# A change to a kernel

A Trainium2 kernel in raw Bass. Each change is traced through the code before it is run; then its result is given, and at the end why.

## The inputs

From the reference program:

~~~python
D_MODEL = 2048
BATCH = 1
SEQ = 256
DEPTH = 2
N_MIXERS = 4
HEAD_DIM = 128
N_HEADS = D_MODEL // HEAD_DIM
N_KV_HEADS = 4
GROUP = N_HEADS // N_KV_HEADS
INNER = N_HEADS * HEAD_DIM
KV_WIDTH = N_KV_HEADS * HEAD_DIM
IDX_HEADS = 16
IDX_DIM = 64
DSA_TOPK = 256
MOBA_BLOCK = 256
MOBA_TOPK = 3
RET_HEADS = 8
RET_QK_DIM = D_MODEL // RET_HEADS
RET_V_DIM = 2 * RET_QK_DIM
RET_INNER = RET_HEADS * RET_V_DIM
RET_CHUNK = 128
Q_BLOCK = 128
ROPE_THETA = 10000.0
EPS = 1e-6
NEG = -1e30
A_WIDTHS = (INNER, KV_WIDTH, KV_WIDTH, INNER, IDX_HEADS * IDX_DIM, IDX_DIM, IDX_HEADS)
B_WIDTHS = (INNER, KV_WIDTH, KV_WIDTH, INNER)
C_WIDTHS = (RET_HEADS * RET_QK_DIM, RET_HEADS * RET_QK_DIM, RET_INNER, RET_INNER)
D_WIDTHS = (INNER, INNER, INNER, INNER, N_HEADS)
DEPTH_2 = 1
NSA_HEADS = 8
NSA_KV_HEADS = 2
NSA_GROUP = NSA_HEADS // NSA_KV_HEADS
NSA_DIM = NSA_HEADS * HEAD_DIM
NSA_KV_DIM = NSA_KV_HEADS * HEAD_DIM
CMP_BLOCK = 32
CMP_STRIDE = 16
SEL_BLOCK = 64
SEL_TOPK = 16
def setup_inputs(seed=0):
    out = dict(first_inputs(seed))
    for name, value in second_inputs(seed + 1).items():
        if name != "x":
            out[name + "_2"] = value
    return out
def setup_inputs(seed=0):
    import zlib
    import numpy as np
    out = dict(_drawn_inputs(seed))
    spreads = {}
    factors = {'a_norm': 2.769,
     'a_q_norm': 8.0,
     'a_k_norm': 8.0,
     'b_norm': 8.0,
     'b_q_norm': 8.0,
     'b_k_norm': 8.0,
     'norm1_w_2': 17.15,
     'dn_norm_w_2': 60.224,
     'cmp_pe_k_2': 200.0,
     'cmp_pe_v_2': 200.0,
     'norm2_w_2': 31.648,
     'norm_f_w_2': 21.952,
     'cmp_w1_k_2': 14.158,
     'cmp_w2_k_2': 14.779,
     'cmp_w1_v_2': 4.279,
     'cmp_w2_v_2': 3.425}
    for name, (base, spread) in spreads.items():
        noise = np.random.default_rng([zlib.crc32(name.encode()), seed]).standard_normal(out[name].shape)
        drawn = base * np.exp(spread * noise) if base else spread * noise
        out[name] = __import__('jax').numpy.asarray(drawn.astype(out[name].dtype))
    for name, factor in factors.items():
        out[name] = (out[name] * factor).astype(out[name].dtype)
    return out
~~~

## The kernel

This version passes the check below. Parts that the changes do not touch are left out, as marked.

~~~python
from collections import namedtuple
from contextlib import ExitStack
import itertools
import numpy as np
import concourse.bass as bass
from concourse import mybir
F32 = mybir.dt.float32
F32R = mybir.dt.float32r
U16 = mybir.dt.uint16
ALU = mybir.AluOpType
ACT = mybir.ActivationFunctionType
AX = mybir.AxisListType
# ... lines 13 to 34 left out
BY_DMA = {key: range(NC_D) for key in ("go.a", "x.b", "go.b", "x.c", "mx.c", "x.d")} | {"h0.d": range(4), "h1.d": range(4), "h2.d": range(2)}
# ... lines 36 to 103 left out
    def did(self, name, *key, by=1):
        sem, line = self.sem(name), SEMAPHORE_OF.get(name, name)
        self.count[line] += by
        assert (name,) + key not in self.value, (name, key)
        self.value[(name,) + key] = self.count[line]
        return sem, by
    def at(self, name, *key):
        sem = self.sem(name)
        if self.told is None:
            return sem, 1
        return sem, self.told[(name,) + key]
Chunk = namedtuple("Chunk", "name first quads parts width row0 k0 xs fresh taker tiles")
def weight_plan():
    chunks, at = [], 0
    def add(name, parts, taker, quads=4, row0=0, k0=0, xs="X", fresh=None, tiles=QK):
        nonlocal at
        chunks.append(Chunk(name, at, quads, parts, sum(p[2] for p in parts), row0, k0, xs, fresh, taker, tiles))
        at += quads
    one = lambda w, col, width=CH: [(w, col, width)]
    for l in "ab":
        w, o, x = l + "_w_in", l + "_w_out", "x." + l
        if l == "a":
            add("a.i0", one(w, INDEX_COL), "act", fresh=x)
            add("a.i1", one(w, INDEX_COL + CH), "act")
            add("a.kw", one(w, INDEX_COL + IH * ID, ID + IH), "act", quads=1, tiles=D // P)
        add(l + ".k", one(w, 2048), "act", fresh=x if l == "b" else None)
        add(l + ".v", one(w, 2560), "act")
        for g in range(NKV):
            add(f"{l}.q{g}", one(w, g * CH), "act")
        for g in range(NKV):
            add(f"{l}.g{g}", one(w, 3072 + g * CH), "act")
        for c in range(NC_D):
            add(f"{l}.o{c}", one(o, c * CH), "dve", fresh="go." + l if c == 0 else None)
    w = "w_in_2"
    for i in range(2):
        for n, c in (("q", 0), ("k", 1), ("v", 2)):
            add(f"c.{n}{i}", one(w, DN_COL + c * DH * HD + i * CH), "act", fresh="x.c" if n + str(i) == "q0" else None)
            if n + str(i) == "q0":
                add("c.nar", [(w, GATE_COL, 3 * N2), (w, AB_COL, 2 * DH)], "act", quads=1, tiles=D // P)
    for i in range(2):
        add(f"c.z{i}", one(w, Z_COL + i * CH), "act")
    for i in range(3):
        add(f"c.kv{i}", one(w, KV_COL + i * CH), "act")
    for i in range(2):
        add(f"c.nq{i}", one(w, Q_COL + i * CH), "act")
    for i in range(8):
        add(f"c.mg{i}", one(w, MERGE_COL + i * CH), "act")
    for c in range(NC_D):
        add(f"c.un{c}", one("w_up_nsa_2", c * CH), "dve", quads=2, fresh="on.c" if c == 0 else None)
        add(f"c.ud{c}", one("w_up_dn_2", c * CH), "dve", quads=2, k0=8, fresh="od.c" if c == 0 else None)
    for c in range(NC_D):
        add(f"c.o{c}", one("w_o_2", c * CH), "dve", fresh="mx.c" if c == 0 else None)
    done = 0
    for p, n in enumerate(FF_PARTS):
        for j in range(done, done + n):
            add(f"d.g{j}", one("w_ffn_gate_2", j * CH), "act", fresh="x.d" if j == 0 else None)
            add(f"d.u{j}", one("w_ffn_up_2", j * CH), "dve")
        for c in range(NC_D):
            add(f"d.p{p}c{c}", one("w_ffn_down_2", c * CH), "dve", quads=n, row0=done * CH, xs="H", fresh=f"h{p}.d" if c == 0 else None)
        done += n
    return chunks
def side_plan(chunks):
    by = {c.name: c for c in chunks}
    starts = {}
    def begin(visit, *task):
        starts.setdefault(visit, []).append(task)
    first = lambda n: 4 * by[n].first
    after = lambda n: 4 * (by[n].first + by[n].quads)
    begin(0, "second_turn")
    for c in range(2, NC_D):
        begin(4 * c - 6, "turn", "x.a", c)
    for c in range(NC_D):
        begin(8 + c, "squares", "a", c)
    begin(11, "roots", "a")
    begin(12, "tables", "a")
    begin(after("a.i0"), "index_rope", 0)
    begin(after("a.i1"), "index_rope", 1)
    begin(after("a.kw") + 1, "narrow", "a.kw")
    begin(after("a.kw") + 4, "index")
    for l in "ab":
        begin(after(l + ".k"), "keys", l)
# ... lines 185 to 193 stand in the diff
        if l == "a":
            begin(after("a.g0"), "tables", "b")
    for before, l in (("a", "b"), ("b", "c"), ("c", "d")):
        for c in range(NC_D):
            begin(after(f"{before}.o{c}"), "squares", l, c)
        for c in range(3):
            begin(after(f"{before}.o{c}") + 1, "halves", "x." + l, c)
            begin(first(before + ".o3") + 4 * (c + 1), "joined", "x." + l, c)
        begin(after(before + ".o3"), "halves", "x." + l, 3)
        begin(after(before + ".o3") + 1, "roots", l)
        begin(after(before + ".o3") + 7, "joined", "x." + l, 3)
    begin(after("c.nar") + 1, "narrow", "c.nar")
    begin(after("c.nar") + 4, "dn_gates")
    for c, n in enumerate("qkv"):
        for s in range(2):
            begin(after(f"c.{n}0") + 9 + 4 * s, "dn_conv", 0, s, c)
            begin(after("c.v1") + 5 + 4 * (2 * c + s), "dn_conv", 1, s, c)
    for s in range(2):
        begin(after("c.k0") + 13 + 4 * s, "dn_norms", 0, s)
        begin(after("c.v1") + 17 + 4 * s, "dn_norms", 1, s)
    for i, c in RAW_BY_DMA:
        begin(after(f"c.{'qkv'[c]}{i}") + 2, "dn_raw", i, c)
    begin(after("c.v0") + 18, "dn", 0)
    begin(after("c.v1") + 32, "dn", 1)
    begin(after("c.kv0") + 24, "dn_out")
    begin(after("c.kv0") + 26, "compress_turn")
    for i in range(3):
        begin(after(f"c.kv{i}") + 1, "nsa_rope", 2 * i)
    begin(after("c.kv2") + 7, "nsa_keys")
    begin(after("c.kv2") + 5, "compress", 0)
    begin(after("c.kv2") + 22, "compress", 1)
    begin(after("c.kv2") + 33, "compressed")
    for g in range(2):
        begin(after(f"c.nq{g}"), "nsa_queries", g)
        begin(after("c.nq1") + 6 + 50 * g, "nsa_attend", g)
    for c in range(2):
        begin(first("c.mg7") + 4 * (c + 1), "turn", "on.c", c)
        begin(first("c.mg7") + 4 * (c + 3), "turn", "od.c", c)
    begin(after("c.mg7"), "merge_gates")
    for c in range(NC_D):
        begin(after(f"c.ud{c}"), "mixed", c)
    for c in range(3):
        begin(after(f"c.ud{c}") + 2, "halves", "mx.c", c)
        begin(first("c.un3") + 4 * (c + 1), "joined", "mx.c", c)
    begin(after("c.ud3") + 1, "halves", "mx.c", 3)
    begin(after("c.ud3") + 8, "joined", "mx.c", 3)
    done = 0
    for p, n in enumerate(FF_PARTS):
        for j in range(n):
            if j in BY_DMA[f"h{p}.d"]:
                begin(after(f"d.u{done + j}") + 1, "halves", f"h{p}.d", j)
                begin(after(f"d.u{done + j}") + 8, "joined", f"h{p}.d", j)
            else:
                begin(after(f"d.u{done + j}") + 1, "turn", f"h{p}.d", j)
        done += n
    for c in range(NC_D - 1):
        begin(after(f"d.p2c{c}"), "squares", "f", c)
        begin(after(f"d.p2c{c}") + 3, "gained", c)
    return starts
def tiles_of(buffer, ch, half):
    mine = buffer[:, half * HK:(half + 1) * HK, :]
    if ch.tiles == QK:
        return mine[:, :, 0:ch.width]
    n = ch.tiles // 2
    return mine.rearrange("p k n -> p (k n)")[:, 0:n * ch.width].rearrange("p (k n) -> p k n", k=n)
def sides_of(tasks, starts, visit, live):
    for name, *args in starts.get(visit, ()):
        if name in tasks:
            live.append(tasks[name](*args))
    for g in list(live):
        if next(g, "over") == "over":
            live.remove(g)
def memory(nc, ctx):
    M = Names()
    sb = lambda name, shape, dt=F32: ctx.enter_context(nc.sbuf_tensor(name, shape, dt))[tuple(slice(0, n) for n in shape)]
    M.X = sb("X", [P, TB, D])
    XH, XL = sb("XH", [P, D // P, T], F32R), sb("XL", [P, D // P, T], F32R)
    M.W = [sb(f"W{i}", [P, QK, CH]) for i in range(4)]
    M.WH = [sb(f"WH{i}", [P, QK, CH], F32R) for i in range(2)]
    M.WL = [sb(f"WL{i}", [P, QK, CH], F32R) for i in range(2)]
    bank = lambda name: ctx.enter_context(nc.psum_tensor(name, [P, CH], F32))
    M.ACC = [bank(f"ACC{t}") for t in range(TB)]
    M.TP = [bank(f"TP{i}") for i in range(2)]
    M.banks = ctx.enter_context(nc.psum_tensor("SCPV", [P, 4, CH], F32))[:, :, :]
    M.SC, M.PV = [M.banks[:, i, :] for i in range(2)], [M.banks[:, 2 + i, :] for i in range(2)]
    M.consts = sb("consts", [P, CONST_COLS])
    c = lambda n: M.consts[:, CONST_AT[n][0]:CONST_AT[n][1]]
    by_block = lambda n: c(n).rearrange("p (t w) -> p t w", t=TB)
    M.ident, M.causal = c("identity"), c("causal")
    M.cos, M.sin, M.cos_i, M.sin_i = by_block("cos"), by_block("sin"), by_block("cos_index"), by_block("sin_index")
    M.gains = sb("gains", [P, 4, D // P])
    M.ss, M.rs = sb("sums_of_squares", [P, 5, NC_D, TB]), sb("reciprocal_roots", [P, 5, TB])
    M.sq8, M.NM, M.SUM = sb("head_squares", [P, 16]), sb("maxima", [P, GRP, TB]), sb("denominators", [P, GRP, TB])
    M.rq = [sb(f"query_roots{g}", [P, TB, GRP]) for g in range(2)]
    M.small = sb("small_tables", [P, 8, TB * DH])
    M.NAR = sb("narrow", [P, TB, NAR])
    M.dn_norms, roots = sb("delta_norms", [P, 2, 8]), sb("root_steps", [P, 116])
    M.root_of, M.root_room, n = {}, {}, 0
    for name, size in dict(norm=TB, keys=8, queries=8, dn0=8, dn1=8, dn_out=16).items():
        M.root_of[name], M.root_room[name], n = roots[:, n:n + size], roots[:, n + size:n + 2 * size], n + 2 * size
    early = ExitStack()
    A = early.enter_context(nc.sbuf_tensor("arena", [P, 22720], F32))
    def cut(at, *shape):
# ... lines 297 to 302 left out
        return flat if len(shape) == 1 else flat.rearrange(f"p ({' '.join(names)}) -> p {' '.join(names)}", **dict(zip(names, shape)))
    M.G = [cut(1024 * i, TB, CH) for i in range(2)]
    M.QI, M.QIT = cut(0, TB, IH * ID), cut(2048, IH // 2, T)
    M.K, M.KT, M.V, M.Q = cut(4096, TB, CH), cut(5120, NKV, T), cut(6144, TB, CH), cut(7168, TB, D)
    M.TM, M.SQ = cut(11264, 2 * CH), cut(12288, 2 * CH)
    own_att = lambda at: (cut(at, GRP, T), [cut(at + 1024 + 384 * i, 3 * P) for i in range(2)], [cut(at + 1792 + 384 * i, 3 * P) for i in range(2)],
                          [cut(at + 2560 + 384 * i, 3 * P) for i in range(2)])
    M.att = own_att(13312)
    M.REL, M.SCORE, M.MASK = [cut(16640 + 384 * i, 3 * P) for i in range(4)], cut(18176, 3 * P), cut(18560, 3 * P)
    M.NT = {"a.kw": cut(6144, T), "c.nar": cut(12288, T)}
    M.KW, M.KI, M.WI, M.KIT, M.TOP = cut(18944, TB, ID + IH), cut(21200, TB, 2, 2 * ID), cut(19360, TB, IH), cut(21712, 2, T), cut(19648, TB, 8)
    M.tables = cut(19664, 4, TB, HD)
    M.QKG = cut(20688, 2, 2, HD)
    M.YT = [cut(1024 * c, HQ, T) for c in range(3)]
    M.m4 = []
    for spare in (12288, 9216):
        room = [3072 + 512 * n for n in range(12)] + [spare + 512 * n for n in range(5)]
        m, own = {}, lambda n: cut(room[n], HQ, P)
# ... lines 321 to 324 left out
        for n, at in dict(TB=room[11], PB=room[11] + 256, LB=room[16], MB=room[16] + 256, SB=room[10]).items():
            m[n] = cut(at, TB, HQ, BK)
        M.m4.append(m)
    M.dn_squares = cut(9216, TB, DH * HD)
    M.RAW = [cut(9216 + 1024 * c, TB, CH) for c in range(3)]
    M.RAW_TURNED = [cut(9216 + 1024 * c, QK, T) for c in range(3)]
    M.RAW_HALVES = cut(17408, 1024).bitcast(U16).rearrange("p (u t w) -> p u t w", u=2, t=TB)
    M.RAW_CROSSED = cut(18432, 1024).bitcast(U16).rearrange("p (n q) -> p n q", q=P)
    M.KV = cut(12288, TB, 6 * 2 * HD)
    M.OD, M.ZG = cut(15360, TB, DH * HD), cut(17408, TB, DH * HD)
    dn = {}
    at = 19456
    for n, size in dict(ones=P, tri=P, lower=P, levels=2 * P, blocks=P, small=6 * BK, conv=24 * 4, dt=DH, alog=DH).items():
        dn[n], at = cut(at, size), at + size
    M.dn, M.dn_consts = dn, cut(19456, 6 * P + 6 * BK)
    M.TM3 = cut(20848, 1024)
    M.MG0, M.MG1 = cut(0, TB, D), cut(9216, TB, D)
    M.HT, M.quarters = [cut(i * HD, HD) for i in range(2)], cut(2 * HD, 2 * NC2)
    M.W1, M.BL = cut(4096, 32, HD), cut(8192, 32, PADC)
    M.att3 = own_att(4096)
    M.BD, M.CP, M.CPT = cut(7424, 2, HQ, HD), cut(8448, TB, P), cut(8704, TB, P)
    M.Q2, M.KC = cut(9216, TB, N2 * HD), cut(11264, 4, T)
    M.ON = cut(17408, TB, N2 * HD)
    M.KS, M.KCT, M.GV4 = cut(19456, 4, T), cut(20480, 2 * PADC), cut(20544, 2 * P)
    M.CW, M.MC, M.NG = cut(21872, 2, HD + 32), cut(22192, TB * HQ * PADC + HQ + TB), cut(22454, HD)
    M.H1, M.GB = [cut(22582 + 30 * j, 2 * NC2) for j in range(2)], cut(22642, 3, TB, N2)
    M.GBS, M.CS = cut(22690, TB, HQ), cut(22698, TB * HQ)
    M.PROBS, M.PROBS_TURNED = cut(13312 + 1792, 6 * P), cut(13312 + 2560, 6 * P)
    M.PROB_HALVES = cut(16640, 6 * P).bitcast(U16).rearrange("p (u w) -> p u w", u=2)
    M.PROBS_CROSSED = cut(16640 + 6 * P, 6 * P).bitcast(U16).rearrange("p (n q) -> p n q", q=P)
# ... lines 355 to 358 left out
    M.SG, M.H = SG, H
    HH, HL = sb("HH", [P, D // P, T], F32R), sb("HL", [P, D // P, T], F32R)
    M.NF = sb("final_gain", [P, D])
# ... lines 362 to 365 left out
    M.HALVES = {l: r[0].bitcast(U16).rearrange("p (u t w) -> p u t w", u=2, t=TB) for l, r in rooms.items()}
    M.CROSSED = {l: r[1].bitcast(U16).rearrange("p (n q) -> p n q", q=P) for l, r in rooms.items()}
    M.JOINED = {"go": [cut(at, QK, T) for at in (4096, 11264, 12288, 4096)], "x": [cut(at, QK, T) for at in (16640, 11264, 13312, 14336)],
                "mx": [cut(at, QK, T) for at in (4096, 5120, 6144, 4096)], "x.d": [cut(at, QK, T) for at in (5120, 6144, 4096, 5120)],
                "h": [late[2].rearrange("p (k q) -> p k q", k=QK)] * 4}
    M.hi, M.lo = {"X": XH, "H": HH}, {"X": XL, "H": HL}
    return M
def sp_program(K):
    nc, M, a, at, did = K.nc, K.M, K.a, K.at, K.did
    sp = nc.sync
    def cross(key, c):
        own, crossed = M.HALVES[K.room(key)], M.CROSSED[K.room(key)]
# ... lines 378 to 390 left out
    for visit in sorted(K.starts):
        for name, *args in K.starts[visit]:
            if name == "halves":
# ... lines 394 to 396 left out
            if name == "attend":
# ... lines 398 to 433 left out
def pe_program(K):
    nc, M, at, did = K.nc, K.M, K.at, K.did
# ... lines 436 to 441 left out
    def turn(key, c):
# ... lines 443 to 454 left out
    def keys(l):
# ... lines 456 to 506 left out
        return (M.att if l in "ab" else M.att3)[2]
    def attend(l, g):
# ... lines 509 to 533 left out
    def index():
# ... lines 535 to 561 left out
    def dn_gates():
        for _ in range(5):
            yield
        G, ones = M.small[:, 1, :], M.dn
        pe.wait_ge(*at("dn_rates"))
        wait_empty("TP0")
        MM(TP[0][:, 0:TB * DH], M.dn["tri"], G, start=True, stop=True)
        MM(TP[0][:, TB * DH:2 * TB * DH], M.dn["ones"], G, start=True, stop=True).then_inc(*did("dn_summed"))
        emptied["TP0"] = ("dn_sums_taken",)
        yield
    def dn_conv(i, s, c):
# ... lines 573 to 575 left out
        pe.wait_ge(*at("acc_taken_act", f"c.{'qkv'[c]}{i}", 1))
# ... lines 577 to 823 left out
    tasks = dict(turn=turn, keys=keys, attend=attend, index=index, dn_gates=dn_gates, dn_conv=dn_conv, dn_norms=dn_norms, dn=dn,
# ... lines 825 to 828 left out
    for _ in turn("x.a", 0):
# ... lines 830 to 832 left out
    def second_turn():
        yield from turn("x.a", 1)
    def narrow(name):
        w = K.width_of[name]
        pe.wait_ge(*at("acc_taken_act", name, 0))
# ... lines 838 to 843 left out
    tasks["narrow"], tasks["second_turn"] = narrow, second_turn
    live, visit, taken = [], 0, [None] * TB
    for ch in K.chunks:
        hi, lo = M.hi[ch.xs], M.lo[ch.xs]
        if ch.tiles != QK:
            n, out = ch.first, M.ACC[0][0:ch.width, 0:T]
            pe.wait_ge(*at(*taken[0], 0))
            for part in range(4):
# ... lines 852 to 860 left out
                sides_of(tasks, K.starts, visit, live)
                visit += 1
            taken[0] = ("acc_taken_act", ch.name)
            continue
        if ch is K.chunks[-1]:
            for t in range(TB):
                for q, half in itertools.product(range(ch.quads), range(QK // HK)):
# ... lines 868 to 880 left out
                    sides_of(tasks, K.starts, visit, live)
                    visit += 1
            continue
        for q in range(ch.quads):
            n, last = ch.first + q, q == ch.quads - 1
            WH, WL = M.WH[K.pair(n)], M.WL[K.pair(n)]
            for half in range(QK // HK):
# ... lines 888 to 890 left out
                for t in range(TB):
# ... lines 892 to 901 left out
                    sides_of(tasks, K.starts, visit, live)
# ... lines 903 to 905 left out
def act_program(K):
    nc, M, a, at, did = K.nc, K.M, K.a, K.at, K.did
    act = nc.scalar
    held = [None]
    def table_of(func):
# ... lines 911 to 914 left out
        elif func in (ACT.Silu, ACT.Sigmoid, ACT.Gelu_apprx_tanh):
# ... lines 916 to 918 left out
    def A(out, in_, func, **how):
        table_of(func)
        return nc.scalar.activation(out, in_, func, **how)
# ... lines 922 to 924 left out
    def turn(key, c):
# ... lines 926 to 935 left out
    def halves(key, c):
        src, ready = K.turned[key]
        own, crossed, x = M.HALVES[K.room(key)], M.CROSSED[K.room(key)], src(c).bitcast(U16).rearrange("p t (w u) -> p t w u", u=2)
# ... lines 939 to 945 left out
        if key[:2] == "go" and c in (1, 2):
            act.wait_ge(*at("queries_roped", key[3], NKV - 1))
        A(K.joined(key, c, 0), crossed[:, 0:TB * QK, :].rearrange("p (t k) q -> p k t q", t=TB), ACT.Copy).then_inc(*did("low_joined", key, c))
        yield
    def joined(key, c):
        gain, hi, k = K.gain_of(key), M.hi[K.xs_of(key)], K.k0_of(key) + QK * c
        whole = K.joined(key, c)
# ... lines 953 to 963 left out
    def squares(l, c):
        i = "abcdf".index(l)
# ... lines 966 to 978 left out
    def roots(l):
        i = "abcdf".index(l)
# ... lines 981 to 985 left out
    def keys(l):
        act.wait_ge(*at("acc_taken_act", l + ".k", 1))
# ... lines 988 to 991 left out
        A(M.sq8[:, 0:8], M.root_of["keys"], ACT.Ln).then_inc(*did("key_logs", l))
# ... lines 993 to 1000 left out
    def queries(l, g):
        act.wait_ge(*at("acc_taken_act", f"{l}.q{g}", 1))
# ... lines 1003 to 1007 left out
        A(rq, M.root_of["queries"], ACT.Ln).then_inc(*did("query_logs", l, g))
        act.wait_ge(*at("query_logs", l, g))
        A(rq, rq, ACT.Exp, scale=-0.5).then_inc(*did("query_root_estimates", l, g))
# ... lines 1011 to 1035 left out
    def attend(l, g):
# ... lines 1037 to 1060 left out
    def index():
# ... lines 1062 to 1075 left out
    def dn_gates():
        E1, G, GC, GL, EKD, EG = (M.small[:, n, :] for n in (4, 1, 0, 3, 6, 5))
        B = M.small[:, 2, :].rearrange("p (t h) -> p t h", t=TB)
# ... lines 1079 to 1081 left out
        A(E1, G, ACT.Abs).then_inc(*did("dn_rates_abs"))
        act.wait_ge(*at("dn_rates_abs"))
        A(E1, E1, ACT.Exp, scale=-1.0).then_inc(*did("dn_rates_exp"))
# ... lines 1085 to 1108 left out
    def dn_conv(i, s, c):
        for _ in range(3):
            yield
        table_of(ACT.Silu)
        act.wait_ge(*at("dn_convolved", i, s, c))
        y = M.YT[c][:, s * PH:(s + 1) * PH, :]
        A(flat(y), flat(y), ACT.Silu).then_inc(*did("dn_activated", i, s, c))
# ... lines 1116 to 1127 left out
        A(norms, norms, ACT.Exp, scale=-0.5).then_inc(*did("dn_norm_estimates", i, s))
# ... lines 1129 to 1172 left out
        yield
        yield
        yield
        for level in range(1, BLOCK_LEVELS):
            block_taken(level)
            if level == 1:
                decay_taken(1)
            yield
            yield
        yield
        for level in range(BLOCK_LEVELS, LEVELS):
            for t in range(TB):
                level_taken(t, level)
                yield
        new_values(0)
        yield
        outputs_taken(0)
        yield
        yield
        new_values(1)
        yield
        outputs_taken(1)
        yield
    def dn_out():
        for i in range(2):
            act.wait_ge(*at("dn_outputs_taken", i, 1))
        A(K.dn_out_room, M.OD, ACT.Square).then_inc(*did("dn_out_squared"))
        yield
        yield
        yield
        act.wait_ge(*at("dn_out_squares"))
        A(M.sq8, M.root_of["dn_out"], ACT.Ln).then_inc(*did("dn_out_logs"))
        act.wait_ge(*at("dn_out_logs"))
        A(M.sq8, M.sq8, ACT.Exp, scale=-0.5).then_inc(*did("dn_out_roots"))
        yield
    def compress_turn():
        yield
        for n in range(2):
            act.wait_ge(*at("compress_transposed", n))
            A(M.KC[:, 2 * n:2 * n + 2, :].rearrange("p h t -> p (h t)"), TP[n][:, :], ACT.Copy).then_inc(*did("compress_turned", n))
            yield
    def compress(j):
        for _ in range(6):
            yield
        act.wait_ge(*at("hidden_multiplied", j))
        A(M.HT[j], SC[j][:, 0:HD], ACT.Copy).then_inc(*did("hidden_taken", j))
        yield
        yield
        yield
        table_of(ACT.Gelu_apprx_tanh)
        act.wait_ge(*at("hidden_summed", j))
        A(M.H1[j], TP[j][:, 0:2 * NC2], ACT.Gelu_apprx_tanh).then_inc(*did("hidden_activated", j))
        yield
    def nsa_keys():
        yield
        for j in range(2):
            act.wait_ge(*at("nsa_keys_transposed", j))
            A(M.KS[:, 2 * j:2 * j + 2, :].rearrange("p h t -> p (h t)"), TP[j][:, :], ACT.Copy).then_inc(*did("nsa_keys_turned", j))
            yield
    def nsa_attend(g):
        yield from queries_turned("c", g, M.att3[0])
        yield
        yield
        act.wait_ge(*at("compressed_topped", g))
        A(M.CP, M.CP, ACT.Exp).then_inc(*did("compressed_exponentiated", g))
        for _ in range(5):
            yield
        act.wait_ge(*at("compressed_transposed", g))
        A(M.CPT.rearrange("p t n -> p (t n)"), TP[0][:, 0:T], ACT.Copy).then_inc(*did("compressed_turned", g))
        yield
        yield
        for t in range(TB):
            act.wait_ge(*at("compressed_outputs", g, t))
            A(M.ON[:, t, g * CH:(g + 1) * CH], PV[t][:, :], ACT.Copy).then_inc(*did("compressed_stored", g, t))
        for b in (1, 2):
            yield from heads_attended("c", (g, b), M.att3)
    def merge_gates():
        act.wait_ge(*at("acc_taken_act", "c.mg7", 1))
        for i in (0, 4, 1, 5, 2, 6, 3, 7):
            x = (M.MG0, M.MG1)[i // 4][:, :, (i % 4) * CH:(i % 4 + 1) * CH]
# ... lines 1253 to 1258 stand in the diff
        act.wait_ge(*at("reciprocal_roots", name[0]))
        act.wait_ge(*at("narrow_transposed", name))
        for t in range(TB):
            ins = A(to[:, t, :], TP[0][:, t * w:(t + 1) * w], ACT.Copy, scale=scale_of(name[0], t))
        ins.then_inc(*did("narrow_taken", name))
        yield
    def take(ch, t):
        l, name = ch.name[0], ch.name[2:]
        if ch.tiles != QK:
            if t == 1:
                act.wait_ge(*at("multiplied", ch.first, 1, 1))
                A(M.NT[ch.name][0:ch.width, :], M.ACC[0][0:ch.width, 0:T], ACT.Copy).then_inc(*did("acc_taken_act", ch.name, 0))
            return
        acc = M.ACC[t][:, 0:ch.width]
        s = scale_of(l, t)
        if name[0] == "i":
            out, f = M.QI[:, t, int(name[1]) * CH:(int(name[1]) + 1) * CH], ACT.Copy
        elif name.startswith("kv"):
            i = int(name[2])
            out, f = M.KV[:, t, i * CH:(i + 1) * CH], ACT.Copy
        elif name.startswith("nq"):
            i = int(name[2])
            out, f = M.Q2[:, t, i * CH:(i + 1) * CH], ACT.Copy
        elif name.startswith("mg"):
            i = int(name[2])
            out, f = (M.MG0, M.MG1)[i // 4][:, t, (i % 4) * CH:(i % 4 + 1) * CH], ACT.Copy
        elif l == "c" and name[0] in "qkv":
            out, f = M.RAW["qkv".index(name[0])][:, t, :], ACT.Copy
        elif name[0] == "z":
            i = int(name[1])
            out, f = M.ZG[:, t, i * CH:(i + 1) * CH], ACT.Silu
        elif l == "d":
            out, f = M.SG[int(name[1:]) % 2][:, t, :], ACT.Silu
        elif name == "k":
            out, f = M.K[:, t, :], ACT.Copy
        elif name == "v":
            out, f = M.V[:, t, :], ACT.Copy
        elif name[0] == "q":
# ... lines 1297 to 1303 stand in the diff
            if K.room_of(ch.name):
                act.wait_ge(*at(*K.room_of(ch.name)))
        act.wait_ge(*at("multiplied", ch.first + ch.quads - 1, 1, t))
        A(out, acc, f, scale=s).then_inc(*did("acc_taken_act", ch.name, t))
    def round_up(n, half):
        ch = K.chunk_of[n]
        if n == 0:
            act.wait_ge(*at(("first_weights_landed", "weights_landed0")[half], 0, 0, half))
        elif half == 0:
            act.wait_ge(*at(f"weights_landed{n % 4}", n, ch.width - ch.parts[-1][2], *(() if ch.tiles == QK else (1,))))
# ... lines 1314 to 1320 stand in the diff
    act.preload_act_table_set("natural_log_exp_and_others")
    held[0] = "log_exp"
    act.wait_ge(*at("gains_landed"))
    for n in range(2):
        for half, _ in enumerate(turn("x.a", n)):
            round_up(n, half)
    act.dma_start(M.consts[:, P:], a["consts"][:, P:]).then_inc(*did("consts_landed", by=16))
    act.dma_start(M.QKG.rearrange("p l n w -> p (l n w)"), a["qk_gains"].partition_broadcast(P)).then_inc(*did("qk_gains_landed", by=16))
    live, visit = [], 0
    for ch in K.chunks:
        for q in range(ch.quads):
            n = ch.first + q
            for half in range(2):
                for t in range(TB):
                    if q == ch.quads - 1 and half == 1 and ch.taker == "act":
                        take(ch, t)
                    sides_of(tasks, K.starts, visit, live)
                    visit += 1
                if n + 2 < K.n_quads:
                    round_up(n + 2, half)
    assert not live
    for t in range(TB):
        act.wait_ge(*at("acc_taken_dve", f"d.p2c{NC_D - 1}", t))
        A(K.square_room[:, t, :], M.X[:, t, (NC_D - 1) * CH:], ACT.Square, accum_out=M.ss[:, 4, NC_D - 1, t:t + 1]).then_inc(*did("last_squares", t))
        root = M.rs[:, 4, t:t + 1]
        act.wait_ge(*at("mean_squares", "f", t))
        A(root, M.root_of["norm"][:, t:t + 1], ACT.Ln).then_inc(*did("log_mean_squares", "f", t))
        act.wait_ge(*at("log_mean_squares", "f", t))
        A(root, root, ACT.Exp, scale=-0.5).then_inc(*did("root_estimates", "f", t))
        act.wait_ge(*at("gained", 1))
        act.wait_ge(*at("reciprocal_roots", "f", t))
        for c in range(2):
            x = M.X[:, t, c * CH:(c + 1) * CH]
            A(x, x, ACT.Copy, scale=root).then_inc(*did("normalised_left", t, c))
def dve_program(K):
    nc, M, at, did = K.nc, K.M, K.at, K.did
    dve, V, TT, TS, STT = nc.vector, nc.vector, nc.vector.tensor_tensor, nc.vector.tensor_scalar, nc.vector.scalar_tensor_tensor
    TP, SC, PV = M.TP, M.SC, M.PV
    heads = lambda ap: ap.rearrange("p t (h w) -> p t h w", w=HD)
    def turn(key, c):
        gain, hi, lo, k0 = K.gain_of(key), M.hi[K.xs_of(key)], M.lo[K.xs_of(key)], K.k0_of(key)
        for j in range(2):
            k = k0 + 4 * c + 2 * j
            dve.wait_ge(*at("turned_hi", key, 2 * c + j))
            if gain is None:
                two = lambda x: x[:, k:k + 2, :].rearrange("p k t -> p (k t)")
                TT(two(lo), TP[j][:, :], two(hi).bitcast(F32), ALU.subtract).then_inc(*did("turned", key, 2 * c + j))
            else:
                STT(lo[:, k, :], TP[j][:, 0:T], gain[:, k:k + 1], hi[:, k, :].bitcast(F32), ALU.mult, ALU.subtract)
                STT(lo[:, k + 1, :], TP[j][:, T:2 * T], gain[:, k + 1:k + 2], hi[:, k + 1, :].bitcast(F32), ALU.mult, ALU.subtract).then_inc(*did("turned", key, 2 * c + j))
            yield
    def halves(key, c):
        src, ready = K.turned[key]
        own, crossed, x = M.HALVES[K.room(key)], M.CROSSED[K.room(key)], src(c).bitcast(U16).rearrange("p t (w u) -> p t w u", u=2)
        dve.wait_ge(*at(*ready(c)))
        V.tensor_copy(own[:, 1], x[:, :, :, 1]).then_inc(*did("high_halves", key, c))
        for _ in range(6):
            yield
        dve.wait_ge(*at("halves_crossed", key, c))
        if K.joined_before(key, c):
            dve.wait_ge(*at("turned", *K.joined_before(key, c)))
        V.tensor_copy(K.joined(key, c, 1), crossed[:, TB * QK:, :].rearrange("p (t k) q -> p k t q", t=TB)).then_inc(*did("high_joined", key, c))
        yield
    def joined(key, c):
        gain, hi, lo, k = K.gain_of(key), M.hi[K.xs_of(key)], M.lo[K.xs_of(key)], K.k0_of(key) + QK * c
        whole = K.joined(key, c)
        yield
        dve.wait_ge(*at("turned_hi", key, 2 * c + 1))
        for j in range(2):
            n = 2 * j
            if gain is None:
                ins = TT(lo[:, k + n:k + n + 2, :], whole[:, n:n + 2, :], hi[:, k + n:k + n + 2, :].bitcast(F32), ALU.subtract)
            else:
                for n in (2 * j, 2 * j + 1):
                    ins = STT(lo[:, k + n, :], whole[:, n, :], gain[:, k + n:k + n + 1], hi[:, k + n, :].bitcast(F32), ALU.mult, ALU.subtract)
            ins.then_inc(*did("turned", key, 2 * c + j))
        yield
    def roots(l):
        i = "abcdf".index(l)
        for c in range(NC_D):
            dve.wait_ge(*at("squares_summed", l, c))
        sums, room = M.root_of["norm"], M.root_room["norm"]
# ... lines 1403 to 1406 left out
        refine(sums, M.rs[:, i, :], room, "norm", l).then_inc(*did("reciprocal_roots", l))
        yield
    def tables(l):
        i, h = "ab".index(l), HD // 2
# ... lines 1411 to 1421 left out
    def refine(x, y, room, *key):
        TT(room, y, y, ALU.mult).then_inc(*did("refined", 0, *key))
        dve.wait_ge(*at("refined", 0, *key))
        STT(room, room, -0.5, x, ALU.mult, ALU.mult).then_inc(*did("refined", 1, *key))
        dve.wait_ge(*at("refined", 1, *key))
        return STT(y, room, 1.5, y, ALU.add, ALU.mult)
    def rotate(x, cos, sin, n, width, tmp, key):
# ... lines 1429 to 1434 left out
        dve.wait_ge(*at("rotated_part", *key))
        TT(x, x, over(cos), ALU.mult).then_inc(*did("rotated_rest", *key))
        if key[0] == "queries" and key[2]:
            yield
        dve.wait_ge(*at("rotated_rest", *key))
        TT(x, x, tm, ALU.add).then_inc(*did(*K.rotated(key)))
    def keys(l):
        yield
        dve.wait_ge(*at("keys_squared", l))
        sums, room = M.root_of["keys"], M.root_room["keys"]
        V.tensor_reduce(sums, M.SQ.rearrange("p (n w) -> p n w", w=HD), AX.X, ALU.add).then_inc(*did("key_square_sums", l))
        dve.wait_ge(*at("key_square_sums", l))
        TS(sums, sums, 1.0 / HD, EPS, ALU.mult, ALU.add).then_inc(*did("key_squares", l))
        yield
        yield
        dve.wait_ge(*at("key_root_estimates", l))
        refine(sums, M.sq8[:, 0:8], room, "keys", l).then_inc(*did("key_roots", l))
        dve.wait_ge(*at("key_roots", l))
        flat = M.K.rearrange("p t (h w) -> p (t h) w", w=HD)
        TT(flat, flat, M.sq8[:, 0:8].unsqueeze(2).to_broadcast([P, 8, HD]), ALU.mult).then_inc(*did("keys_normed", l))
        yield
        dve.wait_ge(*at("keys_normed", l))
        dve.wait_ge(*at("tables_made", l))
        yield from rotate(heads(M.K), M.tables[:, 2], M.tables[:, 3], GRP, HD, M.TM, ("keys", l))
        yield
    def queries(l, g):
        rq = M.rq[g % 2].rearrange("p t h -> p (t h)")
        yield
        dve.wait_ge(*at("queries_squared", l, g))
        sums, room = M.root_of["queries"], M.root_room["queries"]
        V.tensor_reduce(sums, M.SQ.rearrange("p (n w) -> p n w", w=HD), AX.X, ALU.add).then_inc(*did("query_square_sums", l, g))
        dve.wait_ge(*at("query_square_sums", l, g))
        TS(sums, sums, HD * EPS, None, ALU.add).then_inc(*did("query_squares", l, g))
        yield
        yield
        dve.wait_ge(*at("query_root_estimates", l, g))
        refine(sums, rq, room, "queries", l, g).then_inc(*did("query_roots", l, g))
        yield from rotate(heads(M.Q[:, :, g * CH:(g + 1) * CH]), M.tables[:, 0], M.tables[:, 1], GRP, HD, M.TM, ("queries", l, g))
        yield
    def heads_attended(l, g, att, mask, root, store):
        QT, LG, PR, PT = att
        for i in range(GRP + 2):
            yield
            if i < GRP:
                b = i % 2
                dve.wait_ge(*at("scores_multiplied", l, g, i))
                if i == 0 and l in "ab":
                    dve.wait_ge(*at("query_roots", l, g))
                STT(LG[b][:, 0:P], SC[b][:, 0:P], root(0, i), mask[:, 0:P], ALU.mult, ALU.add)
                STT(LG[b][:, P:3 * P], SC[b][:, P:3 * P], root(1, i), mask[:, P:3 * P], ALU.mult, ALU.add).then_inc(*did("scores_masked", l, g, i))
                dve.wait_ge(*at("scores_masked", l, g, i))
                V.tensor_reduce(M.NM[:, i, 0:1], LG[b][:, 0:P], AX.X, ALU.max, negate=True)
                V.tensor_reduce(M.NM[:, i, 1:2], LG[b][:, P:3 * P], AX.X, ALU.max, negate=True).then_inc(*did("scores_topped", l, g, i))
            if i >= 2 and store:
                store(i - 2)
            yield
            yield
            if i < GRP:
                dve.wait_ge(*at("probs_exponentiated", l, g, i))
                V.reciprocal(M.SUM[:, i, :], M.SUM[:, i, :]).then_inc(*did("denominators_inverted", l, g, i))
    def attend(l, g):
        QT, LG, PR, PT = M.att
        mask, rq = M.MASK if l == "a" else M.causal, M.rq[g % 2]
        for offset in range(16):
            h, rest = divmod(offset - 4, 3)
            if 0 <= h < GRP and rest == 0:
                b = h % 2
                dve.wait_ge(*at("scores_multiplied", l, g, h))
                if h == 0:
                    dve.wait_ge(*at("query_roots", l, g))
                    if l == "a":
                        dve.wait_ge(*at("mask_made"))
                STT(LG[b][:, 0:P], SC[b][:, 0:P], rq[:, 0, h:h + 1], mask[:, 0:P], ALU.mult, ALU.add)
                STT(LG[b][:, P:3 * P], SC[b][:, P:3 * P], rq[:, 1, h:h + 1], mask[:, P:3 * P], ALU.mult, ALU.add).then_inc(*did("scores_masked", l, g, h))
                dve.wait_ge(*at("scores_masked", l, g, h))
                V.tensor_reduce(M.NM[:, h, 0:1], LG[b][:, 0:P], AX.X, ALU.max, negate=True)
                V.tensor_reduce(M.NM[:, h, 1:2], LG[b][:, P:3 * P], AX.X, ALU.max, negate=True).then_inc(*did("scores_topped", l, g, h))
            h, rest = divmod(offset - 6, 3)
            if 0 <= h < GRP and rest == 0:
                dve.wait_ge(*at("probs_exponentiated", l, g, h))
# ... lines 1515 to 1521 stand in the diff
        yield
    by_head = lambda ap, n: ap.rearrange("p t (h w) -> p t h w", h=n)
    def index_rope(c):
        dve.wait_ge(*at("acc_taken_act", f"a.i{c}", 1))
        yield from rotate(by_head(M.QI[:, :, c * CH:(c + 1) * CH], CH // ID), M.cos_i, M.sin_i, CH // ID, ID, M.TM, ("index", c))
        yield
    def index():
        dve.wait_ge(*at("narrow_taken", "a.kw"))
        dve.wait_ge(*at("index_rotated", 1))
        for _ in rotate(by_head(M.KW[:, :, 0:ID], 1), M.cos_i, M.sin_i, 1, ID, M.TM, ("index", 2)):
            pass
        dve.wait_ge(*at("index_rotated", 2))
        for odd in range(2):
            V.tensor_copy(M.KI[:, :, odd, odd * ID:(odd + 1) * ID], M.KW[:, :, 0:ID])
            V.memset(M.KI[:, :, odd, (1 - odd) * ID:(2 - odd) * ID], 0.0)
        TS(M.WI, M.KW[:, :, ID:ID + IH], IH ** -0.5, None, ALU.mult).then_inc(*did("index_keys_roped"))
        for _ in range(IH // 4 + 1):
            yield
        blocks = ((0, slice(0, P)), (1, slice(P, 3 * P)))
        for h in range(IH):
            dve.wait_ge(*at("index_taken", h))
            if h:
                dve.wait_ge(*at("index_summed", h - 1))
            else:
                dve.wait_ge(*at("index_keys_roped"))
            for t, cs in blocks:
                w = M.WI[:, t, h:h + 1]
                if h == 0:
                    ins = TS(M.SCORE[:, cs], M.REL[0][:, cs], w, None, ALU.mult)
                else:
                    ins = STT(M.SCORE[:, cs], M.REL[h % 4][:, cs], w, M.SCORE[:, cs], ALU.mult, ALU.add)
            ins.then_inc(*did("index_summed", h))
            yield
        dve.wait_ge(*at("index_summed", IH - 1))
        TT(M.SCORE, M.SCORE, M.causal, ALU.add).then_inc(*did("choice_left", 0))
        for r in range(KEEP // 8):
            dve.wait_ge(*at("choice_left", r))
            for t, cs in blocks:
                ins = V.max(M.TOP[:, t, :], M.SCORE[:, cs])
            ins.then_inc(*did("choice_top", r))
            dve.wait_ge(*at("choice_top", r))
            for t, cs in blocks:
                ins = V.match_replace(M.SCORE[:, cs], M.TOP[:, t, :], M.SCORE[:, cs], REMOVED)
            ins.then_inc(*did("choice_left", r + 1))
            yield
            yield
        dve.wait_ge(*at("choice_left", KEEP // 8))
        TS(M.MASK, M.SCORE, REMOVED / 2, NEG, ALU.is_gt, ALU.mult).then_inc(*did("choice_marked"))
        dve.wait_ge(*at("choice_marked"))
        TT(M.MASK, M.MASK, M.causal, ALU.add).then_inc(*did("mask_made"))
        yield
    def dn_gates():
        by = lambda ap: ap.rearrange("p (t h) -> p t h", t=TB)
        GC, G, B, GL, E1, EG, EKD, BEG = (M.small[:, n, :] for n in range(8))
        over = lambda ap: ap.unsqueeze(1).to_broadcast([P, TB, DH])
        dve.wait_ge(*at("narrow_taken", "c.nar"))
        dve.wait_ge(*at("dn_consts_landed"))
        TT(by(G), M.NAR[:, :, 3 * N2:3 * N2 + DH], over(M.dn["dt"]), ALU.add).then_inc(*did("dn_rates_biased"))
        for _ in range(3):
            yield
        dve.wait_ge(*at("dn_rates_log"))
        STT(G, G, 0.0, E1, ALU.max, ALU.add).then_inc(*did("dn_softplus"))
        dve.wait_ge(*at("dn_softplus"))
        TT(by(G), by(G), over(M.dn["alog"]), ALU.mult).then_inc(*did("dn_rates_scaled"))
        dve.wait_ge(*at("dn_rates_scaled"))
        TS(G, G, -1.0, None, ALU.mult).then_inc(*did("dn_rates"))
        for _ in range(4):
            yield
        dve.wait_ge(*at("dn_sums_taken"))
        TT(EKD, GL, GC, ALU.subtract).then_inc(*did("dn_rest_decay"))
        yield
        yield
        dve.wait_ge(*at("dn_decays"))
        TT(BEG, B, EG, ALU.mult)
        gates = M.NAR[:, :, 0:3 * N2].rearrange("p t (h b) -> p t h b", b=3)
        for b in range(3):
            ins = V.tensor_copy(M.GB[:, b], gates[:, :, :, b])
        ins.then_inc(*did("dn_tables"))
        yield
    def dn_conv(i, s, c):
# ... lines 1602 to 1648 left out
    def dn(i):
# ... lines 1650 to 1656 left out
        GC, G, B, EKD, BEG = 0, 1, 2, 6, 7
# ... lines 1658 to 1688 left out
        for t in range(TB):
            TT(m["R"][t], over_heads(M.dn["tri"]), per_head(of(G, t)), ALU.mult).then_inc(*did("dn_decay_steps", i, t))
# ... lines 1691 to 1752 left out
    def dn_out():
# ... lines 1754 to 1757 left out
        sums, room = M.root_of["dn_out"], M.root_room["dn_out"]
# ... lines 1759 to 1765 left out
        refine(sums, M.sq8, room, "dn_out").then_inc(*did("dn_out_inverse"))
# ... lines 1767 to 1774 left out
        dve.wait_ge(*at("acc_taken_act", "c.z1", 1))
        TT(M.OD, M.OD, M.ZG, ALU.mult).then_inc(*did("dn_out_done"))
        yield
    def nsa_rope(kind):
        dve.wait_ge(*at("acc_taken_act", f"c.kv{kind // 2}", 1))
# ... lines 1780 to 1818 left out
    def nsa_queries(g):
        dve.wait_ge(*at("acc_taken_act", f"c.nq{g}", 1))
# ... lines 1821 to 1877 left out
    def take(ch, t):
# ... lines 1879 to 1882 left out
        if name[0] == "u" and l == "d":
            dve.wait_ge(*at("acc_taken_act", "d.g" + name[1:], t))
# ... lines 1885 to 1917 left out
    tasks = dict(turn=turn, halves=halves, joined=joined, roots=roots, tables=tables, keys=keys, queries=queries, attend=attend, gate=gate, index_rope=index_rope, index=index,
                 dn_gates=dn_gates, dn_conv=dn_conv, dn_norms=dn_norms, dn=dn, dn_out=dn_out, nsa_rope=nsa_rope, compress=compress, compressed=compressed,
                 nsa_queries=nsa_queries, nsa_attend=nsa_attend, mixed=mixed, gained=gained)
    dve.wait_ge(*at("gains_landed"))
    for n in range(2):
        for half, _ in enumerate(turn("x.a", n)):
            rest(n, half)
    live, visit, owed = [], 0, None
    for ch in K.chunks:
        for q in range(ch.quads):
            n = ch.first + q
            for half in range(2):
                for t in range(TB):
# ... lines 1931 to 1934 left out
                    sides_of(tasks, K.starts, visit, live)
# ... lines 1936 to 1940 left out
def pool_program(K):
    nc, M, a, at, did = K.nc, K.M, K.a, K.at, K.did
# ... lines 1943 to 1965 left out
    pool.dma_start(M.dn["conv"], a["dn_conv"]).then_inc(*did("dn_consts_landed", 1, by=16))
# ... lines 1967 to 1973 left out
    for i, c in RAW_BY_DMA:
        raw = M.RAW[c].bitcast(U16).rearrange("p t (w u) -> p t w u", u=2)
        turned = M.RAW_TURNED[c].bitcast(U16).rearrange("p k (t q u) -> p k t q u", t=TB, u=2)
        pool.wait_ge(*at("acc_taken_act", f"c.{'qkv'[c]}{i}", 1))
# ... lines 1978 to 1990 left out
def program(nc, a, out, told):
    with ExitStack() as ctx:
        S = Signals(nc, ctx, told)
        M = memory(nc, ctx)
        K = Names()
        K.nc, K.M, K.a, K.out, K.at, K.did = nc, M, a, out, S.at, S.did
# ... lines 1997 to 2006 left out
        K.turned = {"x.a": (wide(M.X), lambda c: (f"x_landed{c}",)),
# ... lines 2008 to 2010 left out
                    "go.a": (wide(M.Q), lambda c: ("gated", "a", c)),
                    "go.b": (wide(M.Q), lambda c: ("gated", "b", c)),
# ... lines 2013 to 2019 left out
        K.gain_of = lambda key: M.gains[:, "abcd".index(key[2]), :] if key[0] == "x" else None
        K.xs_of = lambda key: "H" if key[0] == "h" else "X"
        K.k0_of = lambda key: 8 if key == "od.c" else 0
        K.rotated = lambda key: {"keys": ("keys_roped",), "queries": ("queries_roped",), "index": ("index_rotated",), "nsa": ("nsa_roped",),
                                 "nsa_queries": ("nsa_queries_roped",)}[key[0]] + key[1:]
        K.room = lambda key: key[-1] if key[0] == "h" else {"go.a": "a", "x.b": "a", "go.b": "b", "x.c": "b"}.get(key, "c")
        K.joined = lambda key, c, half=None: joined_of(M, key, c, half)
        order = [(key, c) for key in BY_DMA for c in BY_DMA[key]]
        K.turned_before = lambda key, c: order[order.index((key, c)) - 1] if order[0] != (key, c) else None
# ... lines 2029 to 2043 left out
def joined_before(key, c):
    if key[0] == "h":
        return (key, 2 * c - 1) if c else None if key == "h0.d" else ("h0.d", 7) if key == "h1.d" else ("h1.d", 7)
    same = {("go.a", 3): ("go.a", 0), ("x.b", 1): ("go.a", 1), ("go.b", 1): ("x.b", 1),
            ("go.b", 3): ("go.b", 0), ("x.c", 1): ("go.b", 1), ("mx.c", 3): ("mx.c", 0), ("x.d", 0): ("mx.c", 1),
            ("x.d", 1): ("mx.c", 2), ("x.d", 2): ("mx.c", 3), ("x.d", 3): ("x.d", 0)}.get((key, c))
    return (same[0], 2 * same[1] + 1) if same else None
def operand_read(chunks, key, c):
    name, q = {"go.a": ("a.g3", c), "x.b": ("a.o3", c), "go.b": ("b.g3", c), "x.c": ("b.o3", c), "mx.c": (("c.un3", "c.ud3")[c // 2], c % 2), "x.d": ("c.o3", c),
               "h0.d": (None, 0), "h1.d": ("d.p0c3", 3), "h2.d": ("d.p1c3", 3)}[key]
    return ("multiplied", next(ch.first for ch in chunks if ch.name == name) + q, 1, 1) if name else None
def room_of(name):
# ... lines 2056 to 2060 left out
    if l == "c" and rest in ("q1", "k1", "v1"):
        return "dn_convolved", 0, 1, "qkv".index(rest[0])
# ... lines 2063 to 2071 left out
def laid_out(inputs):
# ... lines 2073 to 2082 left out
    out["dn_conv"] = np.ascontiguousarray(a["conv_w_2"][0, :, 0, :].reshape(4, 24, P).transpose(2, 1, 0).reshape(P, 96))
# ... lines 2084 to 2098 left out
~~~

## The check

Each version is built for the chip and then run in the instruction-level simulator with its race detector on. The run must end, and the outputs must be finite and agree with the reference within bounds. A version can fail by a data race, a semaphore race, a deadlock, NaN or inf, wrong values, a read of memory that it has not written, or a refusal by the build. The simulator fills memory that was never written with NaN and refuses most reads of bytes that still belong to an earlier tile. The race detector takes semaphore waits and drains, with what follows from them, as order. Queue order serves between TensorE's matmuls and transposes, except in the row-tile case below; on another engine it does not order a compute instruction's write after an earlier compute instruction's read, whatever the distance. It also counts as data races, when nothing orders them, two engines on one PSUM bank and 32-partition quadrant, reads included; two matmuls from different row tiles of one tiling mode into one bank and quadrant; and two Pool instructions in which different Q7 cores both read or both write the same 16 partitions, the cores being counted from each operand's start partition. A wait on an engine's compute instruction covers its earlier compute instructions. Most reads of SBUF or PSUM bytes last written under another tensor's name are refused, padding included.

## Change 1, to the kernel above

~~~diff
--- before.py
+++ after.py
@@ -185,9 +185,11 @@
         for g in range(NKV):
             begin(after(f"{l}.q{g}"), "queries", l, g)
             begin(after(l + ".q0") + 6 + 24 * g + (g >= 2), "attend", l, g)
-            begin(after(f"{l}.g{g}"), "gate", l, g)
+            if g < 2:
+                begin(after(f"{l}.g{g}") + (8, 13)[g], "gate_activated", l, g)
+            begin(after(f"{l}.g{g}") + (9, 14, 0, 0)[g], "gate", l, g)
         for c in range(3):
-            begin(after(f"{l}.g{c}") + 2, "halves", "go." + l, c)
+            begin(after(f"{l}.g{c}") + (12, 16, 2)[c], "halves", "go." + l, c)
             begin(first(l + ".g3") + 4 * (c + 1), "joined", "go." + l, c)
         begin(after(l + ".g3") + 1, "halves", "go." + l, 3)
         begin(after(l + ".g3") + 8, "joined", "go." + l, 3)
@@ -1253,6 +1255,11 @@
             A(x, x, ACT.Sigmoid).then_inc(*did("merge_gated", i))
             yield
             yield
+    def gate_activated(l, g):
+        room = M.G[g].rearrange("p t n -> p (t n)")
+        act.wait_ge(*at("acc_taken_act", f"{l}.g{g}", 1))
+        A(room, room, ACT.Silu).then_inc(*did("gate_activated", l, g))
+        yield
     def narrow(name):
         w, to = K.width_of[name], {"a.kw": M.KW, "c.nar": M.NAR}[name]
         yield
@@ -1297,7 +1304,7 @@
             g = int(name[1])
             out, f = M.Q[:, t, g * CH:(g + 1) * CH], ACT.Copy
         else:
-            out, f = M.G[int(name[1]) % 2][:, t, :], ACT.Silu
+            out, f = M.G[int(name[1]) % 2][:, t, :], ACT.Copy if int(name[1]) < 2 else ACT.Silu
         table_of(f)
         if t == 0:
             act.wait_ge(*at("reciprocal_roots", l))
@@ -1314,7 +1321,7 @@
         if 2 <= n < K.n_quads - 1:
             act.wait_ge(*at("multiplied", n - 2, half, 1))
         A(tiles_of(M.WH[K.pair(n)], ch, half), tiles_of(M.W[n % 4], ch, half), ACT.Copy).then_inc(*did("weights_rounded", n, half))
-    tasks = dict(turn=turn, halves=halves, joined=joined, merge_gates=merge_gates, narrow=narrow, squares=squares, roots=roots, keys=keys, queries=queries, attend=attend, index=index, dn_gates=dn_gates, dn_conv=dn_conv,
+    tasks = dict(turn=turn, halves=halves, joined=joined, gate_activated=gate_activated, merge_gates=merge_gates, narrow=narrow, squares=squares, roots=roots, keys=keys, queries=queries, attend=attend, index=index, dn_gates=dn_gates, dn_conv=dn_conv,
                  dn_norms=dn_norms, dn=dn, dn_out=dn_out, compress_turn=compress_turn, compress=compress, nsa_keys=nsa_keys, nsa_attend=nsa_attend)
     act.dma_start(M.ident, a["consts"][:, 0:P]).then_inc(*did("identity_landed", by=16))
     act.dma_start(M.gains[:, :, :], a["norm_gains"]).then_inc(*did("gains_landed", by=16))
@@ -1515,7 +1522,7 @@
                 V.reciprocal(M.SUM[:, h, :], M.SUM[:, h, :]).then_inc(*did("denominators_inverted", l, g, h))
             yield
     def gate(l, g):
-        dve.wait_ge(*at("acc_taken_act", f"{l}.g{g}", 1))
+        dve.wait_ge(*at("gate_activated", l, g) if g < 2 else at("acc_taken_act", f"{l}.g{g}", 1))
         dve.wait_ge(*at("outputs_taken", l, g, GRP - 1))
         o = M.Q[:, :, g * CH:(g + 1) * CH]
         TT(o, o, M.G[g % 2], ALU.mult).then_inc(*did("gated", l, g))
~~~

### Trace

1. The hunks, in order.
- `side_plan`: adds a task `gate_activated` for g 0 and 1 at `after(g)+8` and `+13`. `gate` moves to offsets 9, 14, 0, 0. `halves` of "go.a"/"go.b" for c = 0, 1, 2 moves from +2 to +12, +16, +2. These touch `M.G`, `M.Q`, `M.HALVES` and `M.CROSSED`.
- `act_program`: new `gate_activated`, a Silu in place over `M.G[g]` [P, 1024], with a new semaphore name "gate_activated".
- ScalarE `take`: g0 and g1 leave the accumulator by Copy; g2 and g3 still by Silu.
- ScalarE `tasks`: registers the new task.
- DVE `gate`: waits on "gate_activated" for g < 2, otherwise on "acc_taken_act".

2. Visit numbers. Each 4-quad chunk is 4 x 2 x 2 = 16 visits. Let Q = after(l.q0). Then after(q3) = Q+48, after(g0) = Q+64, after(g1) = Q+80, after(g2) = Q+96, after(g3) = Q+112.
- `attend` begins at Q+6, Q+30, Q+55 and Q+79. DVE's runs 16 offsets, so the last ends near Q+95.
- `gate_activated` begins at Q+72 and Q+93.
- `gate` begins at Q+73, Q+94, Q+96 and Q+112.
- `halves` begins at Q+76, Q+96, Q+98 and Q+113. Before the change it began at Q+66, Q+82, Q+98 and Q+113.
- `joined` begins at Q+100, Q+104, Q+108 and Q+120.

3. Is the in-place Silu legal and ordered? `M.G[g].rearrange("p t n -> p (t n)")` is an SBUF view of 1024 fp32 per partition, and the function goes through `A`, which calls `table_of`. The task waits `at("acc_taken_act", f"{l}.g{g}", 1)`. That is the t = 1 take, whose wait covers the earlier t = 0 take on the same engine. The bytes are written under the arena's name before the read. This closes.

4. Does applying Silu after the Copy keep the values? The take was `A(out, acc, f, scale=s)`, so Silu(s * acc). Now s * acc is stored in fp32 and Silu is taken of it with unit scale. It is the same function. For g2 and g3 Silu stays in the take and no second one is planned, because of `if g < 2`. This closes.

5. Could `gate` wait on something that comes too late? DVE gate 0 at Q+73 waits for ScalarE's task at Q+72. Gate 1 at Q+94 waits for ScalarE's at Q+93. ScalarE's task needs only its own takes, which lie at the ends of g0 and g1. No cycle is formed by these lines.

6. Could g2's take overwrite `M.G[0]` early? That take falls at visits Q+94 and Q+95 and gate 0 at Q+73. The protecting wait is `act.wait_ge(*at(*K.room_of(ch.name)))`, whose body is left out. If it names "gated" for g-2, it is met by gate 0, which is issued earlier. For g3, the take comes at Q+110 and gate 1 at Q+94. The in-place ScalarE write precedes gate's read by "gate_activated". No fault can be shown here.

7. Are the operands of `halves` ready? For "go.a" the readiness is `("gated", "a", c)`. Gate 0 at Q+73 precedes halves 0 at Q+76; gate 1 at Q+94 precedes Q+96; gate 2 at Q+96 precedes Q+98. All are ahead on DVE's queue and the wait is explicit. This closes.

8. Do the `halves` tasks overlap now? DVE's task is printed whole. It waits `at(*ready(c))`, writes `own[:, 1]` and signals "high_halves". It then yields six times, waits `at("halves_crossed", key, c)`, and reads `crossed`. So a task beginning at visit v writes `own` at v and reaches its crossed wait at v+6.
- Trip c = 0: write at Q+76, crossed wait at Q+82.
- Trip c = 1: write at Q+96, crossed wait at Q+102.
- Trip c = 2: write at Q+98, crossed wait at Q+104.
- Trip c = 3: write at Q+113, crossed wait at Q+119.
Trips 1 and 2 overlap. In the earlier plan Q+82 led to a wait at Q+88, ahead of the write at Q+98.

9. Is `own` one buffer for all c? `own, crossed = M.HALVES[K.room(key)], M.CROSSED[K.room(key)]`, and `K.room` maps "go.a" to "a" and "go.b" to "b" with no c in it. So c = 1 and c = 2 write exactly the same bytes of `own[:, 1]`. SP's `cross(key, c)` takes the same `own` and `crossed`, so a DMA carries `own` into `crossed` and raises "halves_crossed".

10. What orders DVE's c = 2 write at Q+98 after the c = 1 crossing has read `own`? The crossing can start only after "high_halves" of c = 1, issued on DVE at Q+96. Between there and Q+98 DVE's printed side work is:
- gate 2, with waits on "acc_taken_act" of g2 and "outputs_taken" of head 3;
- then halves 2's own wait on "gated".

None derives from the DMA's completion. ScalarE's take of g2 lies at Q+94 and Q+95, before its own halves 1 at Q+96. ScalarE's weight rounding, whose signals DVE's `rest` may follow, waits in the printed lines on landed weights and on PE's "multiplied", not on this crossing. The DVE wait for "halves_crossed" c = 1 stands at Q+102, four visits after the overwrite.

11. Could queue distance serve instead? The Trainium skill's DMA page says the ordering available to an author is the completion semaphore at its full count. DVE's position in its queue says nothing about a DMA's read. SP's `cross` body is left out, but a wait on SP can delay a crossing; it cannot hold DVE's write back. The overwrite is therefore unordered with the read, and high halves of c = 2 could be carried as those of c = 1.

12. Remaining places. "go.b" uses the same offsets, so the overlap recurs in room "b". `crossed` for c = 2 may be guarded on SP; that line is left out. `joined` 1 at Q+104 comes after the high join at Q+102, so the plan there is still in sequence. No wait cycle appears: SP's crossing of c = 1 needs only signals issued by Q+96. No SBUF is added.

13. Weighing. The new Silu path is closed by "gate_activated". The fault is the rescheduling: halves 1 at `after(g1)+16` and halves 2 at `after(g2)+2` are two visits apart on one buffer, while the protecting wait comes six visits after each write. It is unordered on every schedule, first in layer a. Wrong values could follow, but a race report comes first. The forecast is a data race between DVE's write of `own[:, 1]` and the crossing DMA's read.

Verdict before the run: it fails with a data race (chance of passing: 7 in 100).

### Result

The version failed with a data race.

~~~text
RaceCondition: Single-core race (core 0)
WRITE(arena) without proper synchronization with prior op WRITE(arena) which is DVE instruction #342, but this WRITE is only synchronized with DVE instructions through #341.
Prior Instruction I-16889 : DVE TensorCopy wait:S[gated]>=2 out=[dt.uint16@arena_set+5120:[[45440, 128], [1, 1024]]] in=[dt.uint16@arena_set+15361:[[45440, 128], [4096, 2], [2, 512]]]  update:S[high_halves]++1
Current Instruction I-16893 : DVE TensorCopy wait:S[gated]>=3 out=[dt.uint16@arena_set+5120:[[45440, 128], [1, 1024]]] in=[dt.uint16@arena_set+16385:[[45440, 128], [4096, 2], [2, 512]]]  update:S[high_halves]++1
~~~

## Why change 1 failed

Another version passed the same check. Against the failing version:

~~~diff
--- before.py
+++ after.py
@@ -189,7 +189,7 @@
                 begin(after(f"{l}.g{g}") + (8, 13)[g], "gate_activated", l, g)
             begin(after(f"{l}.g{g}") + (9, 14, 0, 0)[g], "gate", l, g)
         for c in range(3):
-            begin(after(f"{l}.g{c}") + (12, 16, 2)[c], "halves", "go." + l, c)
+            begin(after(f"{l}.g{c}") + (12, 14, 6)[c], "halves", "go." + l, c)
             begin(first(l + ".g3") + 4 * (c + 1), "joined", "go." + l, c)
         begin(after(l + ".g3") + 1, "halves", "go." + l, 3)
         begin(after(l + ".g3") + 8, "joined", "go." + l, 3)
~~~

The message names two DVE copies into one place: both have `out` at `arena_set+5120`, 1024 uint16. The waits `gated>=2` and `gated>=3`, with inputs 1024 uint16 apart, mark them as `halves` c = 1 and c = 2 of "go.a". Both write `own[:, 1]`, since `K.room` carries no c.

With after(a.q0) = Q, c = 1 starts at Q+80+16 = Q+96 and reaches its `halves_crossed` wait six yields later, at Q+102. But c = 2 starts at Q+96+2 = Q+98. The second copy is issued before the wait that would cover the first. Its `gated` wait reaches DVE only "through #341", likely gate 2, issued just before copy #342.

The repair starts c = 1 at Q+94, so its wait falls at Q+100, and c = 2 at Q+102. The existing wait again precedes the overwrite: a cure. In the original kernel the starts were Q+82 and Q+98, the wait at Q+88.

The rule is the check's: queue order does not order these DVE writes. On a chip the Vector queue is FIFO, so the reported pair may be harmless there. The same missing wait lets c = 2 overwrite `own` while the crossing DMA may still read it. The Trainium skill's DMA page gives only the completion semaphore as order, so wrong data is possible; not run.

The trace in hindsight. The forecast was right. Steps 8 and 9 decided it: Q+98 comes before the wait at Q+102, on one buffer.

Step 10 is false in "Between there and Q+98 DVE's printed side work is: gate 2". Gate 2 also begins at Q+96, and `begin` appends it before `halves` 1, so it is issued ahead of that copy.

Step 13 names "DVE's write of `own[:, 1]` and the crossing DMA's read"; the reported pair is two DVE writes, left open by the same missing wait.

Steps 6, 10 and 12 leaned on left-out lines: `room_of`, DVE's `rest` and SP's `cross`. The result settles that nothing in them ordered the second copy. The "go.b" recurrence of step 12 follows from the same offsets and is gone in the passing version; the failure there was not run.

To carry over. When a change moves the start visits of tasks that share one staging buffer, recount for each successive pair that the earlier task's completion wait (here six yields after its write) is issued before the later task's write.
